# A change to a kernel

A Trainium2 kernel in Tile. Each change is traced through the code before it is run; then its result is given, and at the end why.

## The inputs

From the reference program:

~~~python
D_MODEL = 1024
BATCH = 1
SEQ = 1024
DEPTH = 1
EPS = 1e-6
SSD_HEAD_DIM = 64
D_SSD = D_MODEL
SSD_HEADS = D_SSD // SSD_HEAD_DIM
SSD_GROUPS = 2
SSD_STATE = 128
CONV_K = 4
SSD_CHUNK = 128
CONV_CH = D_SSD + 2 * SSD_GROUPS * SSD_STATE
ATTN_HEAD_DIM = 64
D_ATTN = D_MODEL
ATTN_Q_HEADS = D_ATTN // ATTN_HEAD_DIM
ATTN_KV_HEADS = 2
Q_PER_KV = ATTN_Q_HEADS // ATTN_KV_HEADS
D_KV = ATTN_KV_HEADS * ATTN_HEAD_DIM
WINDOW = 128
ATTN_SCALE = ATTN_HEAD_DIM ** -0.5
D_MIX = D_SSD + D_ATTN
SPLITS = (D_SSD,
          D_SSD + CONV_CH,
          D_SSD + CONV_CH + SSD_HEADS,
          D_SSD + CONV_CH + SSD_HEADS + D_ATTN,
          D_SSD + CONV_CH + SSD_HEADS + D_ATTN + D_KV)
IN_DIM = D_SSD + CONV_CH + SSD_HEADS + D_ATTN + 2 * D_KV
MOE_GROUPS = 8
EXPERTS_PER_GROUP = 8
N_EXPERTS = MOE_GROUPS * EXPERTS_PER_GROUP
TOP_K = 2
D_FF_EXPERT = D_MODEL // 2
MOE_BLOCK = 128
kernel_name = "hymba_ssd_swa_sink_hmoe_block"
_drawn_inputs = setup_inputs
def setup_inputs(seed: int = 0) -> dict:
    key = jax.random.key(seed)
    ks = jax.random.split(key, 20)
    f32 = jnp.float32
    nrm = lambda k, shp, sc: jax.random.normal(k, shp, f32) * sc
    dt0 = jnp.exp(jax.random.uniform(ks[5], (DEPTH, SSD_HEADS), f32)
                  * (math.log(0.1) - math.log(1e-3)) + math.log(1e-3))
    return {
        "x": nrm(ks[0], (BATCH, SEQ, D_MODEL), 1.0),
        "norm_mix": 1.0 + nrm(ks[1], (DEPTH, D_MODEL), 0.02),
        "w_in": nrm(ks[2], (DEPTH, D_MODEL, IN_DIM), D_MODEL ** -0.5),
        "conv_w": nrm(ks[3], (DEPTH, CONV_K, CONV_CH), CONV_K ** -0.5),
        "conv_b": nrm(ks[4], (DEPTH, CONV_CH), 0.02),
        "dt_bias": dt0 + jnp.log(-jnp.expm1(-dt0)),
        "a_log": jnp.log(jax.random.uniform(ks[6], (DEPTH, SSD_HEADS), f32, 1.0, 16.0)),
        "d_skip": 1.0 + nrm(ks[7], (DEPTH, SSD_HEADS), 0.02),
        "ssd_norm": 1.0 + nrm(ks[8], (DEPTH, D_SSD), 0.02),
        "attn_sinks": nrm(ks[9], (DEPTH, ATTN_Q_HEADS), 0.5),
        "attn_norm": 1.0 + nrm(ks[10], (DEPTH, D_ATTN), 0.02),
        "w_out": nrm(ks[11], (DEPTH, D_MIX, D_MODEL), D_MIX ** -0.5),
        "norm_ffn": 1.0 + nrm(ks[12], (DEPTH, D_MODEL), 0.02),
        "w_router_group": nrm(ks[13], (DEPTH, D_MODEL, MOE_GROUPS), D_MODEL ** -0.5),
        "w_router_expert": nrm(ks[14], (DEPTH, D_MODEL, N_EXPERTS), D_MODEL ** -0.5),
        "w_gate": nrm(ks[15], (DEPTH, N_EXPERTS, D_MODEL, D_FF_EXPERT), D_MODEL ** -0.5),
        "w_up": nrm(ks[16], (DEPTH, N_EXPERTS, D_MODEL, D_FF_EXPERT), D_MODEL ** -0.5),
        "w_down": nrm(ks[17], (DEPTH, N_EXPERTS, D_FF_EXPERT, D_MODEL), D_FF_EXPERT ** -0.5),
        "norm_final": 1.0 + nrm(ks[18], (D_MODEL,), 0.02),
    }
def setup_inputs(seed=0):
    import zlib
    import numpy as np
    out = dict(_drawn_inputs(seed))
    spreads = {}
    factors = {'conv_b': 2.998,
     'd_skip': 5.121,
     'ssd_norm': 3.961,
     'attn_sinks': 6.396,
     'attn_norm': 3.609,
     'norm_ffn': 3.287,
     'norm_final': 2.905}
    for name, (base, spread) in spreads.items():
        noise = np.random.default_rng([zlib.crc32(name.encode()), seed]).standard_normal(out[name].shape)
        drawn = base * np.exp(spread * noise) if base else spread * noise
        out[name] = __import__('jax').numpy.asarray(drawn.astype(out[name].dtype))
    for name, factor in factors.items():
        out[name] = (out[name] * factor).astype(out[name].dtype)
    return out
~~~

## The kernel

This version passes the check below. Parts that the changes do not touch are left out, as marked.

~~~python
from contextlib import ExitStack
import concourse.bass as bass
import concourse.tile as tile
from concourse import mybir
from concourse.bass import ds
from concourse.masks import make_identity
F32 = mybir.dt.float32
F32R = mybir.dt.float32r
BF16 = mybir.dt.bfloat16
I32 = mybir.dt.int32
AF = mybir.ActivationFunctionType
OP = mybir.AluOpType
AX = mybir.AxisListType
PSUM = bass.MemoryType.PSUM
DRAM = bass.MemoryType.DRAM
EPS = 1e-6
D = 1024
SEQ = 1024
HALF = 512
NCH = 4
# ... lines 21 to 26 left out
SLOTS = 64
GCAP = 192
ROWS = (128, GCAP - 128)
REC = 19
NOV = 24
NEG = -1.0e30
FAR = 8192.0
# ... lines 34 to 36 left out
SLOT = ({"x": (9, 10), "xn": (0, 1, 2, 3), "att": (4, 5, 6, 7), "ssd": (8, 9, 10, 0), "o": (1, 2), "hq": 3},
        {"x": (8, 9), "xn": (4, 5, 6, 7), "att": (3, 1, 2, 0), "ssd": (8, 9, 10, 4), "o": (5, 6), "hq": 7})
ORDER = [(2 * n + e, i) for n in range(NEXP // 2) for i in range(6) for e in range(2)]
ROOM = (None,) * 9 + (8, 9, 3, 1, 2, 0, 10, 4, 5, 6, 7) + (None,) * 1
class Block:
    def __init__(self, ctx, tc, a, out):
        self.ctx, self.tc, self.nc, self.a, self.out = ctx, tc, tc.nc, a, out
    def constants(self):
        nc, tc = self.nc, self.tc
        per, fp = self.per, self.fp
        dram = self.ctx.enter_context(tc.tile_pool(name="dram", bufs=1, space=DRAM))
        self.prm = per.tile([128, C_ALL], F32, name="prm")
# ... lines 49 to 51 left out
        self.ident = per.tile([128, 128], F32, name="ident")
        make_identity(nc, self.ident)
        self.incl = fp.tile([128, 128], F32, name="incl")
        nc.gpsimd.affine_select(out=self.incl, in_=self.ones, pattern=[[1, 128]], base=0,
                                channel_multiplier=-1, compare_op=OP.is_ge, fill=0.0)
        self.nsink = fp.tile([128, 16], F32, name="nsink")
        nc.vector.tensor_scalar(self.nsink, self.prm[:, C_SINK:C_SINK + 16], -1.0, None, op0=OP.mult)
        self.before = per.tile([128, 128], BF16, name="before")
        nc.gpsimd.affine_select(out=self.before, in_=self.ones, pattern=[[1, 128]], base=-1,
                                channel_multiplier=-1, compare_op=OP.is_ge, fill=0.0)
        self.ones_b = per.tile([128, 128], BF16, name="ones_b")
        nc.vector.memset(self.ones_b, 1.0)
        self.cur = fp.tile([128, 128], I32, name="cur")
        low = fp.tile([128, 128], F32, name="low", tag="sq", bufs=2)
        nc.gpsimd.affine_select(out=low, in_=self.ones, pattern=[[-1, 128]], base=0,
                                channel_multiplier=1, compare_op=OP.is_ge, fill=0.0)
# ... lines 68 to 72 left out
        self.iota = per.tile([128, 128], F32, name="iota")
        nc.gpsimd.iota(self.iota, pattern=[[1, 128]], base=0, channel_multiplier=0,
                       allow_small_or_imprecise_dtypes=True)
        self.down8 = per.tile([128, 8], F32, name="down8")
        nc.vector.tensor_scalar(self.down8, self.iota[:, 0:8], -1.0, 8.0, op0=OP.mult, op1=OP.add)
# ... lines 78 to 82 left out
        self.rec = per.tile([128, 8, REC], F32, name="rec")
        nc.gpsimd.memset(self.rec, 0.0)
        nc.gpsimd.iota(self.rec[:, :, 0], pattern=[[128, 8]], base=-int(FAR), channel_multiplier=1,
                       allow_small_or_imprecise_dtypes=True)
        self.void = per.tile([128, 2, REC], F32, name="void")
        nc.gpsimd.memset(self.void, 0.0)
        nc.gpsimd.iota(self.void[:, :, 1], pattern=[[128, 2]], base=-int(FAR), channel_multiplier=1,
                       allow_small_or_imprecise_dtypes=True)
        nc.gpsimd.memset(self.void[:, :, 3:11], -1.0)
# ... lines 92 to 97 stand in the diff
        self.hbuf = dram.tile([SEQ, D], F32, name="hbuf")
        self.recs_ov = dram.tile([NOV * SLOTS, REC], F32, name="recs_ov")
        self.acs_d = [dram.tile([64, 128], F32, name=f"acs_d{i}") for i in range(2)]
    def constants_late(self):
        nc = self.nc
        self.wr = self.wp.tile([128, 8, 72], F32, name="wr")
        self.tc.keep_in_program_order(nc.scalar.dma_start(self.wr, self.a["w_router"]))
        nc.vector.tensor_tensor(self.wr, self.wr,
                                self.prm[:, C_GFFN:C_GFFN + 8, None].to_broadcast([128, 8, 72]),
                                op=OP.mult)
        n = NOV * SLOTS // 128
# ... lines 109 to 118 left out
    def half_unit(self, src):
# ... lines 120 to 124 left out
        nc.scalar.activation(hi, raw, AF.Copy)
        nc.gpsimd.tensor_tensor(lo, raw, hi.bitcast(F32), op=OP.subtract)
        return hi, lo
    def pe(self, mm):
        return self.tc.keep_in_program_order(mm)
    def pieces_ahead(self, sources, n=2):
        ready = []
        for src in sources:
            ready.append(self.half_unit(src))
            if len(ready) > n:
                yield ready.pop(0)
        yield from ready
    def mm_steps(self, ps, w, acts, first, last):
        h, l = w
        nk = len(acts)
        for k in range(nk):
            for part in range(2):
                self.pe(self.nc.tensor.matmul(ps, h[:, k, :], acts[k][:, part, :],
                                              start=first and k == part == 0, stop=False))
                yield
        for k in range(nk):
            self.pe(self.nc.tensor.matmul(ps, l[:, k, :], acts[k][:, 0, :], start=False,
                                          stop=last and k == nk - 1))
            yield
    def mm(self, ps, w, acts, first, last):
# ... lines 150 to 164 left out
    def rooms_in(self, hf):
# ... lines 166 to 169 left out
        self.squares = self.fp.tile([128, HALF], F32, name="xsq", tag="gsq", bufs=1)
# ... lines 171 to 184 left out
    def norm_row(self):
        out = {}
        steps = self.scale_steps(self.squares, D, "row0", out, 0)
# ... lines 188 to 215 left out
    def projections(self, units, x, out):
        ready = self.pieces_ahead([self.a["w_in"][u, j] for u in units for j in range(2)])
        for u in units:
            ps = self.ps_a.tile([128, HALF], F32, name="acc")
            for j in range(2):
                steps = self.mm_steps(ps, next(ready), x[4 * j:4 * j + 4], j == 0, j == 1)
# ... lines 222 to 226 left out
        ps = self.ps_a.tile([128, HALF], F32, name="acc")
# ... lines 228 to 232 left out
    def keep_warm(self, pool, n):
        ps = pool.tile([128, 128], F32, name="warm", tag="t" if pool is not self.ps_m else "m")
        for _ in range(n):
            self.tc.keep_in_program_order(
                self.nc.tensor.matmul(ps, self.ident, self.ident, start=True, stop=True))
    def conv(self, ps, ct, dst, hf):
# ... lines 239 to 248 left out
        acc = dst
# ... lines 250 to 257 left out
        nc.vector.scalar_tensor_tensor(dst, th, 1.0, acc, op0=OP.add, op1=OP.mult)
    def prepare_ssd(self, hf):
        nc = self.nc
        fp = self.fp
        ps = self.ps_a.tile([128, HALF], F32, name="acc")
# ... lines 263 to 273 left out
        nc.scalar.activation(dtT, ps if hf else dtT, AF.Identity, bias=self.prm[:, C_DTB:C_DTB + 1])
        yield
        pt = self.ps_m.tile([128, 64], F32, name="m")
# ... lines 277 to 323 left out
        rows = fp.tile([64, 128], F32, name="rows", bufs=1)
        nc.vector.tensor_copy(rows, pr)
        nc.scalar.dma_start(self.acs_d[hf], rows)
    def prepare_bc(self):
# ... lines 328 to 330 left out
        for g in range(2):
# ... lines 332 to 337 left out
            pt = self.ps_m.tile([128, NCH, 128], F32, name="m")
# ... lines 339 to 412 left out
    def add_square(self, acc, u, first, eng=None):
# ... lines 414 to 420 left out
    def scale_row(self, acc, n, name, columns=False):
        row = self.wp.tile([128, HALF], F32, name=name, bufs=1)
        ps = self.ps_m.tile([128, HALF], F32, name="m")
# ... lines 424 to 443 left out
        ps = self.ps_m.tile([128, HALF], F32, name="m")
# ... lines 445 to 456 left out
        rows[key] = row
        yield
    def attention_pair(self, hf, i, q):
# ... lines 460 to 483 left out
        nc.vector.tensor_reduce(m, T, axis=AX.X, op=OP.min)
        den = fp.tile([128, 2, NCH], F32, name="den", bufs=1)
        for b in range(NCH):
            for h in range(2):
                nc.scalar.activation(T[:, h, b, :], T[:, h, b, :], AF.Exp, bias=m[:, h, b:b + 1], scale=-1.0,
                                     accum_out=den[:, h, b:b + 1])
# ... lines 490 to 496 left out
        for bp in range(2):
            pt = self.ps_m.tile([128, 4, 128], F32, name="m")
# ... lines 499 to 534 left out
    def mixer(self, hf):
# ... lines 536 to 539 left out
        att, ssd, rows = [], [], {}
        slots = SLOT[hf]
# ... lines 542 to 589 left out
        def values():
            pt = self.ps_m.tile([128, NCH, 128], F32, name="m")
# ... lines 592 to 614 left out
        def play(stream, length, events):
            at = 0
# ... lines 617 to 624 left out
        first = 24 * (len(units) - 24)
        at = lambda u: 24 * (u - units[0])
        prep, bc = self.prepare_ssd(hf), self.prepare_bc()
# ... lines 628 to 633 left out
        A = {}
# ... lines 635 to 644 left out
        events += [(at(6) + 26, step(bc)), (at(6) + 32, step(bc)), (early + 70, lambda: load(0)),
                   (early + 71, lambda: next(dec[0]))]
        events += [(at(7) + 10, lambda: scores(0)), (at(7) + 22, lambda: next(A[0]))]
        play(stream, first + 72, sorted(events, key=lambda e: e[0]))
        G = {}
        for i in range(PAIRS):
            def heads(i=i):
                G[i] = self.ssd_pair(i, xs[i], zs[i])
                next(G[i])
            def scanned(i=i):
                next(G[i])
                gated(i, self.u, self.col(C_GSSD, i))
            def summed(i=i):
                next(A[i])
                attended(i, self.o.rearrange("p c l -> p (c l)"))
            events = [(10, step(A[i])), (18, step(A[i])), (20, step(A[i])), (21, lambda i=i: next(dec[i])),
                      (28, summed), (30, heads), (42, lambda i=i: next(G[i])), (62, scanned)]
            if i + 1 < PAIRS:
                events += [(34, lambda i=i: scores(i + 1)), (46, lambda i=i: next(A[i + 1])),
                           (50, lambda i=i: load(i + 1)), (66, lambda i=i: next(dec[i + 1]))]
                if i == 4:
                    first_row = self.scale_steps(self.gsq0, 512, "row0", rows, 0)
                    events += [(26, step(first_row)), (44, step(first_row))]
                length = 72
            else:
                last = [self.scale_steps(asq, D, "row2", rows, 2)]
                events += [(48, step(last[0])), (60, step(last[0])),
                           (94, lambda: last.append(self.scale_steps(self.gsq, 512, "row1", rows, 1))),
                           (94, lambda: next(last[1]))]
# ... lines 674 to 677 left out
            if i + 1 == PAIRS:
                self.last_row = last[1]
            if i == 3:
                self.gsq0 = self.gsq
    def project_out(self, hf):
        nc, wp = self.nc, self.wp
        ssd, att, rows = self.mix
        slots = SLOT[hf]
        sl = slice(hf * HALF, hf * HALF + HALF)
        xs = self.a["xT"].rearrange("(p m) t -> m p t", m=8)
        lg = self.ps_s.tile([128, NCH, 72], F32, name="s")
        ss = wp.tile([128, NCH, 8], F32, name="ss", bufs=1)
        ot = [self.slot(n).bitcast(F32) for n in slots["o"]]
        hqt = self.slot(slots["hq"]).bitcast(F32)
# ... lines 692 to 694 left out
        def out_of(m):
            o = ot[m // 4][:, m // 2 % 2, m % 2, :]
            for c in range(NCH):
                self.pe(nc.tensor.matmul(lg[:, c, :], o[:, c * 128:(c + 1) * 128], self.wr[:, m, :],
                                         start=m == 0 and c == 0, stop=m == 7, skip_group_check=True))
            pt = self.ps_m.tile([128, NCH, 128], F32, name="m")
# ... lines 701 to 707 stand in the diff
            dst = self.hbuf[sl, m * 128:(m + 1) * 128].rearrange("(c p) d -> p c d", p=128)
            nc.scalar.dma_start(dst, hq)
        row = None
        for part in (0, 2, 1):
            if part == 2:
                yield self
# ... lines 714 to 717 left out
            if part == 1 and hf == 0:
                self.norm_rooms(1)
            for m in range(8):
                if part == 2 and m == 1:
                    next(self.last_row)
                ps = self.ps_a.tile([128, HALF], F32, name="acc")
                if part == 0:
                    yield from self.mm_steps(ps, next(ready), ssd[:4], True, True)
                elif part == 1:
                    for n, _ in enumerate(self.mm_steps(ps, next(ready), ssd[4:], True, True)):
                        if n == 7 and m:
                            out_of(m - 1)
                else:
                    for j in range(2):
                        for _ in self.mm_steps(ps, next(ready), att[4 * j:4 * j + 4], j == 0, j == 1):
                            pass
                o = ot[m // 4][:, m // 2 % 2, m % 2, :]
                if part == 0:
                    nc.sync.dma_start(o, xs[m, :, sl])
                if part == 1:
                    t = self.tp.tile([128, HALF], F32, name="otmp", tag="sq", bufs=2)
                else:
                    t = hqt[:, m // 2 % 2, m % 2, :]
                with self.tc.high_priority():
                    nc.vector.tensor_tensor(t, ps, rows[part], op=OP.mult)
# ... lines 743 to 748 stand in the diff
                            self.add_square(self.squares, self.x[k], k == 0, nc.gpsimd)
                    if m == 4:
                        row = self.norm_row()
                        next(row)
                    if m == 5:
                        next(row)
                    if m > 4:
                        for k in range(*{5: (0, 3), 6: (3, 6), 7: (6, 8)}[m]):
                            self.norm_scale(k)
                elif part == 1:
                    self.norm_split(m, nc.gpsimd)
# ... lines 760 to 771 stand in the diff
        def t3(name, n):
            return wp.tile([128, NCH, n], F32, name=name, bufs=1)
        def bc(x, n):
            return x.to_broadcast([128, NCH, n])
        def first_max(x, one, top):
            nc.vector.tensor_reduce(top, x, axis=AX.X, op=OP.max)
            c = t3("fm", 8)
            nc.vector.tensor_tensor(c, x, bc(top, 8), op=OP.is_equal)
            nc.vector.tensor_tensor(c, c, self.down8[:, None, :].to_broadcast([128, NCH, 8]), op=OP.mult)
            idx = t3("fi", 1)
            nc.vector.tensor_reduce(idx, c, axis=AX.X, op=OP.max)
            nc.vector.tensor_tensor(one, self.down8[:, None, :].to_broadcast([128, NCH, 8]), bc(idx, 8),
                                    op=OP.is_equal)
            return idx
        def own_group(dst, x64):
            w = wp.tile([128, NCH, 8, 8], F32, name="own", bufs=1)
            nc.vector.tensor_tensor(w, x64.rearrange("p c (g e) -> p c g e", g=8),
                                    oneg[:, :, :, None].to_broadcast([128, NCH, 8, 8]), op=OP.mult)
            nc.vector.tensor_reduce(dst, w.rearrange("p c g e -> p c e g"), axis=AX.X, op=OP.add)
        half = slice(NCH * hf, NCH * hf + NCH)
# ... lines 792 to 813 stand in the diff
            self.pe(nc.tensor.matmul(rk, self.ones_b,
                                     self.member[0][:, c, None, :].to_broadcast([128, NCH, 72]),
                                     start=c == 0, stop=False, skip_group_check=True))
        self.pe(nc.tensor.matmul(rk, self.before, A, start=hf == 0, stop=False, skip_group_check=True))
        for c in range(NCH - 1):
            self.pe(nc.tensor.matmul(rk[:, c + 1:, :], self.ones_b,
# ... lines 820 to 837 stand in the diff
        nc.vector.tensor_reduce(s1, ss, axis=AX.X, op=OP.add)
        self.rsqrt(s1, s1, D)
        pe = t3("pe", 8)
        nc.vector.tensor_tensor(pe, Lg, bc(topg, 8), op=OP.subtract)
        nc.vector.tensor_tensor(pe, pe, bc(s1, 8), op=OP.mult)
        nc.scalar.activation(pe, pe, AF.Exp)
        pg = t3("pg", 1)
        nc.vector.tensor_reduce(pg, pe, axis=AX.X, op=OP.add)
        nc.vector.reciprocal(pg, pg)
        nc.vector.tensor_tensor(v2, v2, v1, op=OP.subtract)
        nc.vector.tensor_tensor(v2, v2, s1, op=OP.mult)
        nc.scalar.activation(v2, v2, AF.Exp)
        nc.vector.tensor_scalar(v1, v2, 1.0, None, op0=OP.add)
        nc.vector.reciprocal(v1, v1)
        nc.vector.tensor_tensor(v1, v1, pg, op=OP.mult)
        nc.vector.tensor_tensor(v2, v2, v1, op=OP.mult)
        gate = rec[:, :, 11:19]
        nc.vector.tensor_tensor(gate, one1, bc(v1, 8), op=OP.mult)
        nc.vector.tensor_tensor(g2, one2, bc(v2, 8), op=OP.mult)
        nc.vector.tensor_tensor(gate, gate, g2, op=OP.add)
        nc.vector.tensor_tensor(self.over[:, half, :], oneg, bc(bad, 8), op=OP.mult)
    def run(self):
        tc, ctx = self.tc, self.ctx
        self.per = ctx.enter_context(tc.tile_pool(name="per", bufs=1))
# ... lines 862 to 865 left out
        self.ps_s = dense.enter_context(tc.tile_pool(name="ps_s", bufs=2, space=PSUM))
        self.ps_m = dense.enter_context(tc.tile_pool(name="ps_m", bufs=4, space=PSUM))
        front = ExitStack()
        self.fp = front.enter_context(tc.tile_pool(name="front", bufs=1))
# ... lines 870 to 875 left out
        self.tp = self.fp
        for _ in self.out_part:
# ... lines 878 to 881 left out
        self.tp = dense.enter_context(tc.tile_pool(name="late", bufs=1, side="right"))
        for _ in self.out_part:
# ... lines 884 to 888 left out
    def load(self, e, i, queue=None):
        n = self.nw % len(ROOM)
        self.nw += 1
        if ROOM[n] is None:
# ... lines 893 to 907 left out
    def prefetch(self, part, m):
        have = {0: 0, 2: m, 1: 9 + m // 2, 3: len(ROOM) - 3}[part]
        while len(self.chunks) < have:
            self.load(*ORDER[self.nw], self.nc.sync)
    def weights(self, e, i):
        while len(self.chunks) < 2:
            self.load(e, 2 * i + len(self.chunks))
        a, b = self.chunks.pop(0), self.chunks.pop(0)
        return [t.rearrange("p (a n) -> p a n", a=2 if i == 2 else 4) for t in (a, b)]
    def record_sums(self, pool, tag, ps, g, t, q, halves):
        nc, n = self.nc, ROWS[t]
        for half in halves:
            at = self.place[:, NCH * half:NCH * half + NCH]
            if g or t:
                at = pool.tile([128, NCH], F32, name="at", bufs=4)
                nc.vector.tensor_scalar(at, self.place[:, NCH * half:NCH * half + NCH],
                                        -float(g * GCAP + 128 * t), None, op0=OP.add)
            oh = pool.tile([128, NCH, n], F32, name=f"roh{t}", tag=tag or f"roh{t}", bufs=2 if tag == "xe" else 1)
            nc.vector.tensor_tensor(oh, self.iota[:, None, :n].to_broadcast([128, NCH, n]),
                                    at[:, :, None].to_broadcast([128, NCH, n]), op=OP.is_equal)
            yield
            for c in range(NCH):
                self.tc.keep_in_program_order(
# ... lines 931 to 940 stand in the diff
                pass
            nc.vector.tensor_tensor(self.ahead[q, t, :], ps[q, t, :], self.void[q, t, :], op=OP.add)
    def records(self, g):
        nc, mp = self.nc, self.mp
        ps = self.ps_t.tile([128, 2, REC], F32, name="t")
        rt = mp.tile([128, 2, REC], F32, name="rt", bufs=3)
        idx = mp.tile([128, 2], I32, name="idx", bufs=3)
        for t, n in enumerate(ROWS):
            q = slice(0, n)
            yield from self.record_sums(mp, "xe" if t and not g else "ye", ps, g, t, q, (0, 1) if g else (1,))
            base = self.void[q, t, :] if g else self.ahead[q, t, :]
            with self.tc.high_priority():
                nc.vector.tensor_tensor(rt[q, t, :], ps[q, t, :], base, op=OP.add)
            nc.vector.tensor_scalar(idx[q, t:t + 1], rt[q, t, 0:1], FAR, None, op0=OP.add)
        self.recs[g] = rt, idx
    def weave(self, main, *others):
        n = 0
        others = list(others)
        for _ in main:
            n += 1
            if n % 3 == 0 and others:
                if next(others[0], self) is self:
                    others.pop(0)
        for o in others:
            for _ in o:
                pass
    def slots(self, n):
        nc, mp = self.nc, self.mp
        g, pr = divmod(n, 4)
        rt = self.recs[g][0]
        oh = mp.tile([128, 2, 2, SLOTS], F32, name="oh", bufs=1)
        for t, rows in enumerate(ROWS):
            q, shape = slice(0, rows), [rows, 2, SLOTS]
            nc.vector.tensor_tensor(oh[q, t], self.iota[q, None, :SLOTS].to_broadcast(shape),
                                    rt[q, t, 3 + 2 * pr:5 + 2 * pr, None].to_broadcast(shape), op=OP.is_equal)
        return n, rt, oh
    def slot_infos(self, n, rt, oh):
        nc, mp = self.nc, self.mp
        pr = n % 4
        ps = self.ps_t.tile([128, REC], F32, name="t")
        for t, rows in enumerate(ROWS):
            q = slice(0, rows)
            self.pe(nc.tensor.matmul(ps, oh[q, t].rearrange("p e s -> p (e s)"), rt[q, t, :],
                                     start=t == 0, stop=t == 1))
        idx = mp.tile([128, 1], I32, name="sidx", bufs=3)
        nc.vector.tensor_scalar(idx, ps[:, 0:1], FAR, None, op0=OP.add)
        info = mp.tile([128, 3], F32, name="info", bufs=3)
        nc.vector.tensor_scalar(info[:, 0:1], ps[:, 1:2], FAR, None, op0=OP.add)
        nc.vector.tensor_copy(info[:, 1:2], ps[:, 2:3])
        for e in range(2):
            own = slice(SLOTS * e, SLOTS * e + SLOTS)
            c = 11 + 2 * pr + e
            nc.vector.tensor_scalar(info[own, 2:3], ps[own, c:c + 1], 2.0, None, op0=OP.mult)
        GT = mp.tile([128, GCAP], F32, name="GT", bufs=2)
        nc.vector.tensor_scalar(GT, self.rowno, info[:, 0:1], 0.5, op0=OP.is_equal, op1=OP.mult)
        return idx, info, GT
    def gather(self, n, idx):
        self.nc.gpsimd.indirect_dma_start(
            out=self.xg[n % 2], out_offset=None, in_=self.hbuf,
            in_offset=bass.IndirectOffsetOnAxis(ap=idx, axis=0),
            bounds_check=SEQ - 1, oob_is_err=False)
    def channels(self, n, xe, k4):
        nc = self.nc
        ps = self.ps_t.tile([128, 4, 2 * SLOTS], F32, name="t")
# ... lines 1005 to 1011 left out
        return self.mp.tile([128, 8, 2 * SLOTS], F32, name="xe", bufs=2)
    def piece(self, a):
        if not self.chunks:
            self.load(*ORDER[self.nw])
        return self.chunks.pop(0).rearrange("p (a n) -> p a n", a=a)
# ... lines 1017 to 1019 left out
    def pair_in(self, xe, ps):
        for h in range(2):
            w = [self.piece(4) for _ in range(2)]
            for k in range(4):
                for e in range(2):
                    self.pe(self.nc.tensor.matmul(
                        ps[64 * e:64 * e + 64, :], xe[:, 4 * h + k, SLOTS * e:SLOTS * e + SLOTS],
                        w[e][:, k, :], start=h == k == 0, stop=h == 1 and k == 3))
                yield
    def gate_act(self, pg, info):
        sh = self.mp.tile([128, 2, FF], F32, name="sh", bufs=1)
        self.nc.scalar.activation(sh[:, 0], pg, AF.Silu, scale=info[:, 1:2])
        return sh
    def hidden(self, sh, pu, info):
        nc = self.nc
        hid = sh[:, 1].rearrange("q (c p) -> q c p", c=4)
        for j in range(2):
            cols = slice(256 * j, 256 * j + 256)
            nc.vector.scalar_tensor_tensor(hid[:, 2 * j:2 * j + 2, :],
                                           pu[:, cols].rearrange("q (p a) -> q a p", a=2), info[:, 1:2],
                                           sh[:, 0, cols].rearrange("q (p a) -> q a p", a=2),
                                           op0=OP.mult, op1=OP.mult)
        return hid
    def hidden_rows(self, hid):
        nc = self.nc
        pt = self.ps_t.tile([128, 4, 128], F32, name="t")
        for c in range(4):
            self.pe(nc.tensor.transpose(pt[:, c, :], hid[:, c, :], self.ident))
        hT = self.mp.tile([128, 4, 128], F32, name="hTe", bufs=1)
        for j in range(2):
            nc.vector.tensor_copy(hT[:, 2 * j:2 * j + 2], pt[:, 2 * j:2 * j + 2])
        return hT
    def pair_out(self, n, hT, info):
        nc, mp = self.nc, self.mp
        ps = [self.bank() for _ in range(2)]
        for j in range(2):
            w = [self.piece(2) for _ in range(2)]
            for a in range(2):
                for half in range(2):
                    for e in range(2):
                        self.pe(nc.tensor.matmul(ps[half][64 * e:64 * e + 64, :],
                                                 hT[:, 2 * j + a, 64 * e:64 * e + 64],
                                                 w[e][:, a, 512 * half:512 * half + 512],
                                                 start=j == a == 0, stop=j == a == 1))
        y = mp.tile([128, D], F32, name="ye", tag="ye", bufs=1)
        for half, o in enumerate(self.halves(self.xg[n % 2])):
            v = lambda t: t.rearrange("q (p k) -> q p k", k=8)
            nc.vector.scalar_tensor_tensor(v(y[:, 512 * half:512 * half + 512]), v(ps[half]), info[:, 2:3], o,
                                           op0=OP.mult, op1=OP.add)
# ... lines 1069 to 1081 stand in the diff
        for t, rows in enumerate(ROWS):
# ... lines 1083 to 1089 stand in the diff
        for w, half in ((wg, 0), (wu, 1)):
            for k in range(8):
                for j in range(2):
                    nc.tensor.matmul(pg[64 * j:64 * j + 64, half, :], x[:, k, :],
                                     w[k // 4][:, k % 4, 256 * j:256 * j + 256], start=k == 0, stop=k == 7)
        sil = mp.tile([128, 256], F32, name="sil", tag="goh", bufs=1)
        nc.scalar.activation(sil, pg[:, 0, :], AF.Silu)
        hid = mp.tile([128, 2, 128], F32, name="hid", bufs=1)
        nc.vector.tensor_tensor(hid, sil.rearrange("q (p a) -> q a p", a=2),
                                pg[:, 1, :].rearrange("q (p a) -> q a p", a=2), op=OP.mult)
        pt = self.ps_t.tile([128, 2, 2, SLOTS], F32, name="t")
        for a in range(2):
            nc.tensor.transpose(pt[:, a].rearrange("p j s -> p (j s)"), hid[:, a, :], self.ident)
        hT = mp.tile([128, 2, 2, SLOTS], F32, name="hTe", bufs=2)
        nc.vector.tensor_copy(hT, pt)
        return hT
    def expert_out(self, hT, wd):
        pd = self.ps_d.tile([128, 512], F32, name="d")
        for n in range(4):
            j, a = divmod(n, 2)
            for half in range(2):
                self.nc.tensor.matmul(pd[64 * half:64 * half + 64, :], hT[:, a, j, :],
                                      wd[j][:, a, 512 * half:512 * half + 512], start=n == 0, stop=n == 3)
        return pd
    def halves(self, h):
        o = h.rearrange("q (k p) -> q p k", k=8)
        return o[:, 0:64, :], o[:, 64:128, :]
    def scatter(self, dst, idx, src, n, group):
        st = self.nc.gpsimd.indirect_dma_start(
            out=dst, out_offset=bass.IndirectOffsetOnAxis(ap=idx, axis=0), in_=src, in_offset=None,
            bounds_check=n - 1, oob_is_err=False)
# ... lines 1121 to 1133 stand in the diff
        small = nc.vector if last else nc.gpsimd
        small.tensor_tensor(r, r, s[q, 1:2], op=OP.add)
        nc.scalar.activation(r, r, AF.Sqrt, bias=self.eps[q], scale=1.0 / D)
        nc.vector.reciprocal(r, r)
        nc.scalar.activation(y[q, 0:512], y[q, 0:512], AF.Copy, scale=r)
        if last:
            nc.vector.tensor_scalar(y[q, 512:1024], y[q, 512:1024], r, None, op0=OP.mult)
        else:
            nc.scalar.activation(y[q, 512:1024], y[q, 512:1024], AF.Copy, scale=r)
        self.scatter(self.out, idx, y[q], SEQ, self.stores)
    def experts(self, ctx):
        nc, tc = self.nc, self.tc
        self.mp = ctx.enter_context(tc.tile_pool(name="mp", bufs=1, side="right", reuse_waits="tile"))
        self.ps_t = ctx.enter_context(tc.tile_pool(name="ps_t", bufs=2, space=PSUM))
        self.ps_c = ctx.enter_context(tc.tile_pool(name="ps_c", bufs=1, space=PSUM))
        self.ps_w = ctx.enter_context(tc.tile_pool(name="ps_w", bufs=1, space=PSUM))
        mp = self.mp
        self.xg = [mp.tile([128, D], F32, name=f"xg{i}") for i in range(2)]
        for h in self.xg:
            nc.gpsimd.memset(h, 0.0)
        self.rowno = mp.tile([128, GCAP], F32, name="rowno")
        nc.gpsimd.iota(self.rowno, pattern=[[1, GCAP]], base=0, channel_multiplier=0,
                       allow_small_or_imprecise_dtypes=True)
        self.warm = mp.tile([1, 1], F32, name="warm")
# ... lines 1158 to 1187 stand in the diff
            self.weave(self.pair_in(xe, pu), *([self.records(g + 2)] if pr == 1 and g + 2 < GROUPS else []))
            todo = self.slots(n + 2) if n + 2 < pairs else None
            hid = self.hidden(sh, pu, info)
            if n + 1 < pairs:
                xe = self.xe_tile()
                self.channels(n + 1, xe, 0)
            hT = self.hidden_rows(hid)
            if n + 1 < pairs:
                self.channels(n + 1, xe, 4)
            else:
                tc.keep_in_program_order(nc.scalar.activation(self.warm, self.warm, AF.Sqrt))
            if todo:
                toks[n + 2] = self.slot_infos(*todo)
            if before and pr == 0:
                self.finish(*before[:2])
                tc.keep_in_program_order(nc.scalar.activation(self.warm, self.warm, AF.Silu))
            y = self.pair_out(n, hT, info)
            if pr == 0:
                a0, a1, a2 = [self.ps_c.tile([128, 512], F32, name=f"c{i}") for i in range(3)]
                acc = [(a0, a1), (a2[0:64], a2[64:128])]
            if pr == 0 and g == 1:
                self.overflow_table()
            before = (n, acc, GT, y)
        self.combine(*before)
        self.finish(*before[:2])
    def overflow_table(self):
        nc, mp = self.nc, self.mp
        def t(name, *n, dt=F32):
            nonlocal used
            size, at = 1, used
# ... lines 1218 to 1220 left out
            v = room[:, at:used] if dt == F32 else room[:, at:used].bitcast(dt)[:, :size]
# ... lines 1222 to 1224 left out
        room = mp.tile([128, 1024], F32, name="room", tag="xe", bufs=2)
# ... lines 1226 to 1232 left out
        rk = self.ps_t.tile([128, 9, 8], F32, name="t")
        nc.tensor.matmul(rk, self.ones_b, cum, start=True, stop=False, skip_group_check=True)
        nc.tensor.matmul(rk[:, :8, :], self.before, ob, start=False, stop=True, skip_group_check=True)
        R = t("oR", 9, 8)
        nc.vector.tensor_copy(R, rk)
        lim = t("olim", 16)
        nc.gpsimd.iota(lim, pattern=[[SLOTS, 16]], base=0, channel_multiplier=0,
# ... lines 1240 to 1245 left out
        nc.vector.tensor_reduce(nb, more, axis=AX.X, op=OP.add)
# ... lines 1247 to 1256 left out
        nc.vector.tensor_reduce(dst, row, axis=AX.X, op=OP.add)
        nc.vector.tensor_scalar(dst, dst, FAR, None, op0=OP.add)
# ... lines 1259 to 1263 left out
        nc.gpsimd.iota(num, pattern=[[1, NOV]], base=0, channel_multiplier=0,
                       allow_small_or_imprecise_dtypes=True)
# ... lines 1266 to 1269 left out
        nc.vector.tensor_reduce(gid, past, axis=AX.X, op=OP.add)
        nc.vector.tensor_copy(self.ovt[:, 0:NOV], gid[0:1, :])
        nc.vector.tensor_copy(self.ovt[:, NOV:NOV + 1], base[0:1, 8:9])
    def overflow(self):
        nc, tc = self.nc, self.tc
        mp = self.mp = self.ctx.enter_context(tc.tile_pool(name="ovp", bufs=1, side="right"))
        self.ps_g = self.ctx.enter_context(tc.tile_pool(name="po_g", bufs=2, space=PSUM))
        self.ps_d = self.ctx.enter_context(tc.tile_pool(name="po_d", bufs=2, space=PSUM))
        self.ps_t = self.ctx.enter_context(tc.tile_pool(name="po_t", bufs=2, space=PSUM))
        blocks = nc.values_load(self.ovt[0:1, NOV:NOV + 1], min_val=0, max_val=NOV)
        with tc.For_i(0, blocks, 1) as i:
# ... lines 1281 to 1285 left out
            idx = mp.tile([64, 1], I32, name="oidx", bufs=1)
# ... lines 1287 to 1295 left out
            for k in range(8):
                pt = self.ps_t.tile([128, SLOTS], F32, name="t")
# ... lines 1298 to 1312 left out
                             mp.tile([64, 512], F32, name="junk", bufs=1), True)
# ... lines 1314 to 1316 left out
def host_layout(v):
# ... lines 1318 to 1320 left out
    cols = []
# ... lines 1322 to 1334 left out
    rows = np.concatenate([np.arange(1024)] + [1024 + pair(i) for i in range(8)])
# ... lines 1336 to 1378 left out
~~~

## The check

Each version is built for the chip and then run in the instruction-level simulator with its race detector on. The run must end, and the outputs must be finite and agree with the reference within bounds. A version can fail by a data race, a semaphore race, a deadlock, NaN or inf, wrong values, a read of memory that it has not written, or a refusal by the build. The simulator fills memory that was never written with NaN and refuses most reads of bytes that still belong to an earlier tile. Tile gives a tile its slot at its first write; tiles of one tag take their slots in the order in which the code first writes them, while other ready work may be reordered; a deadlock over slots is found when the kernel is built.

## Change 1, to the kernel above

~~~diff
--- before.py
+++ after.py
@@ -92,6 +92,7 @@
         self.eps = per.tile([128, 1], F32, name="eps")
         nc.vector.memset(self.eps, EPS)
         self.place = per.tile([128, 8], F32, name="place")
+        self.first = per.tile([128, 8, 2], F32, name="first")
         self.over = per.tile([128, 8, 8], F32, name="over")
         self.ovt = per.tile([1, NOV + 1], I32, name="ovt")
         self.ov_stores = []
@@ -701,7 +702,10 @@
             for c in range(NCH):
                 self.pe(nc.tensor.transpose(pt[:, c, :], o[:, c * 128:(c + 1) * 128], self.ident))
             hq = hqt[:, m // 2 % 2, m % 2, :].rearrange("p (c l) -> p c l", l=128)
-            nc.vector.tensor_copy(hq, pt)
+            if m == 7:
+                nc.scalar.activation(hq, pt, AF.Copy)
+            else:
+                nc.vector.tensor_copy(hq, pt)
             for c in range(NCH):
                 junk = wp.tile([128, 128], F32, name="junk", bufs=1)
                 nc.scalar.activation(junk, pt[:, c, :], AF.Square, accum_out=ss[:, c, m:m + 1])
@@ -743,6 +747,8 @@
                 nc.vector.tensor_tensor(o, o, t, op=OP.add)
                 if hf == 1:
                     self.prefetch(part, m)
+                    if part == 1 and m == 4:
+                        self.records_ahead()
                 elif part == 2:
                     if m < 4:
                         for k in (2 * m, 2 * m + 1):
@@ -760,12 +766,17 @@
         out_of(7)
         if hf == 1:
             self.prefetch(3, 0)
-            self.records_ahead()
         steps = self.route(hf, lg, ss)
         next(steps)
         if hf == 0:
             self.finish_route = lambda: next(steps, None)
         else:
+            next(steps)
+            ps = self.ps_s.tile([128, 1], F32, name="s")
+            self.first_sums(self.tp, 1, ps)
+            self.first_idx = self.per.tile([128, 1], I32, name="first_idx")
+            with self.tc.high_priority():
+                nc.vector.scalar_tensor_tensor(self.first_idx, ps, FAR, self.ahead_no, op0=OP.add, op1=OP.add)
             next(steps, None)
     def route(self, hf, lg, ss):
         nc, wp = self.nc, self.wp
@@ -792,22 +803,21 @@
         rec = self.rec[:, half, :]
         Lg, Le = lg[:, :, 0:8], lg[:, :, 8:72]
         oneg, topg = t3("oneg", 8), t3("topg", 1)
-        gsel = t3("gsel", 1)
-        gi = first_max(Lg, oneg, topg)
         lin, one1, one2 = t3("lin", 8), t3("one1", 8), t3("one2", 8)
         v1, v2 = t3("v1", 1), t3("v2", 1)
-        own_group(lin, Le)
-        nc.vector.tensor_scalar(gsel, gi, -float(GCAP), 8.0 * GCAP, op0=OP.mult, op1=OP.add)
-        first_max(lin, one1, v1)
-        nc.vector.scalar_tensor_tensor(lin, one1, NEG, lin, op0=OP.mult, op1=OP.add)
-        first_max(lin, one2, v2)
         loc = t3("loc", 8)
-        nc.vector.tensor_tensor(loc, one1, one2, op=OP.add)
         A = self.member[hf]
-        nc.vector.tensor_tensor(A[:, :, 0:64].rearrange("p c (g e) -> p c g e", g=8),
-                                oneg[:, :, :, None].to_broadcast([128, NCH, 8, 8]),
-                                loc[:, :, None, :].to_broadcast([128, NCH, 8, 8]), op=OP.mult)
-        nc.vector.tensor_copy(A[:, :, 64:72], oneg)
+        with self.tc.high_priority():
+            gi = first_max(Lg, oneg, topg)
+            own_group(lin, Le)
+            first_max(lin, one1, v1)
+            nc.vector.scalar_tensor_tensor(lin, one1, NEG, lin, op0=OP.mult, op1=OP.add)
+            first_max(lin, one2, v2)
+            nc.vector.tensor_tensor(loc, one1, one2, op=OP.add)
+            nc.vector.tensor_tensor(A[:, :, 0:64].rearrange("p c (g e) -> p c g e", g=8),
+                                    oneg[:, :, :, None].to_broadcast([128, NCH, 8, 8]),
+                                    loc[:, :, None, :].to_broadcast([128, NCH, 8, 8]), op=OP.mult)
+            nc.vector.tensor_copy(A[:, :, 64:72], oneg)
         yield
         rk = self.ps_m.tile([128, NCH, 72], F32, name="m")
         for c in range(NCH * hf):
@@ -820,18 +830,25 @@
                                      A[:, c, None, :].to_broadcast([128, NCH - 1 - c, 72]),
                                      start=False, stop=c == NCH - 2, skip_group_check=True))
         if hf == 1:
-            self.keep_warm(self.ps_m, 8)
-        g2 = t3("g2", 8)
+            self.keep_warm(self.ps_m, 4)
+        gsel, g2, rg, bad = t3("gsel", 1), t3("g2", 8), t3("rg", 1), t3("bad", 1)
         pos = rec[:, :, 3:11]
-        own_group(lin, rk[:, :, 0:64])
-        nc.vector.scalar_tensor_tensor(pos, lin, 1.0, loc, op0=OP.add, op1=OP.mult)
-        rg = t3("rg", 1)
-        nc.vector.tensor_tensor(g2, rk[:, :, 64:72], oneg, op=OP.mult)
-        nc.vector.tensor_reduce(rg, g2, axis=AX.X, op=OP.add)
-        bad = t3("bad", 1)
-        nc.vector.tensor_reduce(bad, pos, axis=AX.X, op=OP.max)
-        nc.vector.tensor_scalar(bad, bad, float(SLOTS) + 0.5, None, op0=OP.is_ge)
-        nc.vector.scalar_tensor_tensor(bad, rg, float(GCAP) - 0.5, bad, op0=OP.is_ge, op1=OP.max)
+        behind = nc.vector.tensor_scalar(gsel, gi, -float(GCAP), 8.0 * GCAP, op0=OP.mult, op1=OP.add)
+        if hf == 1:
+            self.pe(behind)
+        with self.tc.high_priority():
+            own_group(lin, rk[:, :, 0:64])
+            nc.vector.scalar_tensor_tensor(pos, lin, 1.0, loc, op0=OP.add, op1=OP.mult)
+            nc.vector.tensor_tensor(g2, rk[:, :, 64:72], oneg, op=OP.mult)
+            nc.vector.tensor_reduce(rg, g2, axis=AX.X, op=OP.add)
+            nc.vector.tensor_reduce(bad, pos, axis=AX.X, op=OP.max)
+            nc.vector.tensor_scalar(bad, bad, float(SLOTS) + 0.5, None, op0=OP.is_ge)
+            nc.vector.scalar_tensor_tensor(bad, rg, float(GCAP) - 0.5, bad, op0=OP.is_ge, op1=OP.max)
+            one0 = t3("one0", 1)
+            nc.vector.scalar_tensor_tensor(one0, bad, 0.5, oneg[:, :, 0:1], op0=OP.is_lt, op1=OP.mult)
+            nc.vector.tensor_tensor(self.first[:, half, :], pos[:, :, 0:2], bc(one0, 2), op=OP.mult)
+        if hf == 1:
+            yield
         nc.vector.tensor_tensor(rg, gsel, rg, op=OP.add)
         nc.vector.scalar_tensor_tensor(self.place[:, half, None], bad, FAR, rg, op0=OP.mult, op1=OP.add)
         s1 = rec[:, :, 2:3]
@@ -931,10 +948,24 @@
                     nc.tensor.matmul(ps[q, t, :], oh[:, c, :], self.rec[:, NCH * half + c, :],
                                      start=half == halves[0] and c == 0,
                                      stop=half == halves[-1] and c == NCH - 1))
+    def first_sums(self, pool, half, ps):
+        nc = self.nc
+        oh = pool.tile([128, NCH, 2, SLOTS], F32, name="oh0", tag="roh0" if pool is self.tp else "xe",
+                       bufs=1 if pool is self.tp else 2)
+        with self.tc.high_priority():
+            nc.vector.tensor_tensor(oh, self.iota[:, None, None, 1:SLOTS + 1].to_broadcast([128, NCH, 2, SLOTS]),
+                                    self.first[:, NCH * half:NCH * half + NCH, :, None]
+                                    .to_broadcast([128, NCH, 2, SLOTS]), op=OP.is_equal)
+        for c in range(NCH):
+            self.pe(nc.tensor.matmul(ps, oh[:, c].rearrange("p e s -> p (e s)"),
+                                     self.rec[:, NCH * half + c, 0:1], start=c == 0, stop=c == NCH - 1))
     def records_ahead(self):
         nc = self.nc
         ps = self.ps_s.tile([128, 2, REC], F32, name="s")
         self.ahead = self.per.tile([128, 2, REC], F32, name="ahead")
+        self.first_sums(self.tp, 0, ps[:, 0, 0:1])
+        self.ahead_no = self.per.tile([128, 1], F32, name="ahead_no")
+        nc.vector.tensor_copy(self.ahead_no, ps[:, 0, 0:1])
         for t, n in enumerate(ROWS):
             q = slice(0, n)
             for _ in self.record_sums(self.tp, None, ps, 0, t, q, (0,)):
@@ -1069,13 +1100,11 @@
         return y
     def combine(self, n, acc, GT, y):
         pr = n % 4
-        at = 0
-        for t, rows in enumerate(ROWS):
-            for half in range(2):
-                self.pe(self.nc.tensor.matmul(acc[t][half], GT[:, at:at + rows],
+        for half in range(2):
+            for t, rows in enumerate(ROWS):
+                self.pe(self.nc.tensor.matmul(acc[t][half], GT[:, 128 * t:128 * t + rows],
                                               y[:, 512 * half:512 * half + 512],
                                               start=pr == 0, stop=pr == 3))
-            at += rows
     def finish(self, n, acc):
         g = n // 4
         last = g + 1 == GROUPS
@@ -1083,7 +1112,7 @@
             done = self.mp.tile([128, D], F32, name="done", tag="xe" if t else "ye", bufs=2 if t else 1)
             self.finish_rows([o.rearrange("q (p k) -> q p k", k=8) for o in acc[t]],
                              self.recs[g][1][:rows, t:t + 1], slice(0, rows), done,
-                             self.mp.tile([128, 512], F32, name="junk", bufs=1), last)
+                             self.mp.tile([128, 512], F32, name="junk", bufs=1), last, last and t == 1)
     def expert_hidden(self, x, wg, wu):
         nc, mp = self.nc, self.mp
         pg = self.ps_g.tile([128, 2, 256], F32, name="g")
@@ -1121,13 +1150,17 @@
         for other in group:
             self.tc.declare_no_dep(st.ins, other.ins, reason="rows of other tokens")
         group.append(st)
-    def finish_rows(self, parts, idx, q, y, junk, last):
+    def finish_rows(self, parts, idx, q, y, junk, last, squares=False):
         nc, mp = self.nc, self.mp
         s = mp.tile([128, 2], F32, name="sfin", bufs=2)
         for h, o in enumerate(parts):
             cols = slice(512 * h, 512 * h + 512)
-            nc.scalar.activation(junk[q].rearrange("q (p k) -> q p k", k=8), o, AF.Square,
-                                 accum_out=s[q, h:h + 1])
+            if squares:
+                nc.vector.scalar_tensor_tensor(y[q, cols].rearrange("q (p k) -> q p k", k=8), o, 1.0, o,
+                                               op0=OP.mult, op1=OP.mult, accum_out=s[q, h:h + 1])
+            else:
+                nc.scalar.activation(junk[q].rearrange("q (p k) -> q p k", k=8), o, AF.Square,
+                                     accum_out=s[q, h:h + 1])
             nc.vector.tensor_tensor(y[q, cols].rearrange("q (p k) -> q p k", k=8), o,
                                     self.gfin[q, cols].rearrange("q (p k) -> q p k", k=8), op=OP.mult)
         r = s[q, 0:1]
@@ -1158,30 +1191,39 @@
         nc.vector.memset(self.warm, 1.0)
         self.stores, self.recs = [], {}
         self.nbank = 0
+        self.gather(0, self.first_idx)
         for _ in self.records(0):
             pass
-        self.keep_warm(self.ps_t, 2)
-        toks = {0: self.slot_infos(*self.slots(0))}
-        self.gather(0, toks[0][0])
+        toks = {}
         while self.nw < len(ROOM):
             self.load(*ORDER[self.nw], nc.gpsimd)
         self.gfin = mp.tile([128, D], F32, name="gfin")
         nc.scalar.dma_start(self.gfin, self.a["gfin"][None].to_broadcast([128, D]))
         nc.vector.memset(self.ovt, 0)
-        toks[1] = self.slot_infos(*self.slots(1))
         xe = self.xe_tile()
         for k4 in (0, 4):
             self.channels(0, xe, k4)
+        def first_slots():
+            for n in range(2):
+                toks[n] = self.slot_infos(*self.slots(n))
+                yield
+            self.gather(1, toks[1][0])
+            yield from self.records(1)
         pairs = 4 * GROUPS
         acc, before = None, None
         for n in range(pairs):
             g, pr = divmod(n, 4)
-            _, info, GT = toks.pop(n)
-            if n + 1 < pairs:
+            if 0 < n < pairs - 1:
                 self.gather(n + 1, toks[n + 1][0])
             pg = self.bank()
-            self.weave(self.pair_in(xe, pg), *([self.records(1)] if n == 0 else []))
-            if before:
+            gate = self.pair_in(xe, pg)
+            if n + 1 == pairs:
+                for _ in range(4):
+                    next(gate)
+                self.combine(*before)
+            self.weave(gate, *([first_slots()] if n == 0 else []))
+            _, info, GT = toks.pop(n)
+            if before and n + 1 < pairs:
                 self.combine(*before)
             sh = self.gate_act(pg, info)
             pu = self.bank()
~~~

### Trace

1. Hunks in order.
   - `constants`: new `per` tile `first` [128,8,2].
   - `out_of`: the m=7 evacuation of `pt` (tag "m") moves to ScalarE.
   - `project_out`: `records_ahead()` moves from after `out_of(7)` to part 1, m=4, hf=1. After the route's second `next`, a "s" tile [128,1], `first_sums` and `first_idx` are added.
   - `route`, first part: `high_priority`; the `gsel` operation, which reads `gi`, leaves this part.
   - `route`, second part: `gsel` is written after the rank matmuls, under `self.pe(behind)` for hf=1. New `one0` and `first`, and a second yield for hf=1.
   - `first_sums` and `records_ahead`: one-hot in tag "roh0", matmuls into `ps[:, 0, 0:1]`, then `ahead_no`.
   - `combine`: loop order swapped.
   - `finish`/`finish_rows`: squares on VectorE for the last group's t=1.
   - `experts`: early `gather(0, first_idx)`, `first_slots` woven into pair 0, and `combine` moved into the last gate.

2. `first`: columns 0:4 are written by route(0), 4:8 by route(1), through `self.first[:, half, :]`. `first_sums(..., 0, ...)` at m=4 of hf=1 reads columns 0:4. The rest of route(0) runs when `finish_route` is called, and that call is in left-out lines; nothing printed contradicts an earlier call. `one0` multiplies [128,4,1] by `oneg[:, :, 0:1]`, which is legal in SBUF.

3. Are the numbers in `first_idx` right? `rec` column 0 is token - 8192. A slot filled by half 0 gives `ahead_no` = token - 8192 and half-1 sum 0; adding FAR gives the token. An empty slot gives 8192, beyond `SEQ - 1`, and is skipped over the zeroed `xg`. The one-hot compares with iota 1..64 because `pos` is one-based, whereas `slots` compares with 0..63 after `void` adds -1. The two agree. `scalar_tensor_tensor(self.first_idx, ps, FAR, self.ahead_no` has a single PSUM input.

4. PSUM tag "s", bufs=2: `lg`(1), the ahead `ps`, then the [128,1] `ps`. Is the third stuck behind `lg`, whose last reader `tensor_tensor(pe, Lg, ...)` comes after the last `next`? The ahead tile's readers (`ahead_no` and the `self.ahead` adds) all precede the third tile and do not depend on it. Slots come from a free pool, so that slot serves. Inside the ahead tile, `first_sums` ends its group before `record_sums` starts on the same columns, and the `ahead_no` read lies between them as a tracked dependency.

5. "roh0", bufs=1: `oh0` is 4*2*64*4 = 2048 bytes and `roh0` is 4*128*4 = 2048 bytes. Each is consumed by its own matmuls before the next is written, so it closes.

6. `route`, first part, traced for tile lifetimes. `first_max` makes `idx = t3("fi", 1)`, and `t3` gives `wp.tile(..., name=name, bufs=1)`: one slot for all tiles named "fi". Trips in one route:
   - fi#1 is `gi`, written by `tensor_reduce(idx, c, ...)` on `Lg`.
   - fi#2 comes from `first_max(lin, one1, v1)`.
   - fi#3 comes from `first_max(lin, one2, v2)`.

   Before the change, the last reader of fi#1 was `tensor_scalar(gsel, gi, ...)`, placed ahead of fi#2. Now that reader stands after `yield`, the rank matmuls and `keep_warm`. The first write of fi#2 must wait for the release of fi#1, hence for `behind`.

7. Does that block hf=0? There `behind` is an unconstrained VectorE operation whose only input is `gi`. Ready work may be reordered, so it can run ahead of fi#2's write and free the slot. No cycle for hf=0.

8. For hf=1: `if hf == 1: self.pe(behind)`, where `pe` returns `self.tc.keep_in_program_order(mm)`. What holds `behind`? Kept instructions before it are the `rk` matmuls and the four `keep_warm` matmuls. `matmul(rk, self.before, A, ...)` reads `A`. `A` is written from `loc`, `loc` from `one1` and `one2`, and those through `bc(idx, 8)` from fi#2 and fi#3. The candidate cycle is:
   - fi#2's write waits for the release of fi#1;
   - that release waits for `behind`;
   - `behind`, kept in order, waits for the `rk` matmuls;
   - the matmuls wait for `A`, hence for fi#2.

9. How far does the order reach? If it holds an instruction behind everything earlier on its own engine, fi#2's write is itself an earlier VectorE operation and the cycle is shorter. If it spans kept instructions of all engines, step 8 stands. If it orders kept instructions of one engine alone, `behind` would be free, because no other kept VectorE instruction is printed.
   The uses `keep_in_program_order(nc.scalar.activation(self.warm, self.warm, AF.Sqrt))` and the Silu one bear on this. Those two are already ordered by the data in `self.warm`, so keeping them has a purpose only against other instructions. The first two readings fit this; both give a cycle. The implementation is not printed, so this is strong but not certain.

10. `finish_rows` with `squares`: `o` comes from `acc[t]`, here `a2[0:64]` and `a2[64:128]`, both `ps_c` PSUM. `scalar_tensor_tensor(y..., o, 1.0, o, ...)` passes two PSUM tensor inputs. The Trainium skill's PSUM page says VectorE takes at most one, and that with two the chip reads the second as zeros without an error. The sums of squares for t=1 of the last group would then be 0 and the scale about 1/sqrt(EPS): finite, wrong rows. Whether the builder refuses it or the simulator models it is not shown. This is a second fault, met at tracing if refused, otherwise only in a run.

11. `out_of(7)` on ScalarE: `pt` is read from PSUM and `hq` written in SBUF as fp32, which is legal; the Square operations that follow are on the same engine. It closes.

12. `combine` order: GT columns are 0:128 for t=0 and 128:192 for t=1, the same ranges as before. Each accumulator gets start at pr=0 and stop at pr=3. The two halves of `a2` sit on partitions 0-63 and 64-127, different quadrants, so one `start` does not clear the other's bits.

13. `experts`: `gather(0, first_idx)` comes after the `xg` memsets and reads `hbuf` after its tracked stores. For n=0, `toks.pop(0)` follows the weave, which drains `first_slots`, so `toks[0]` and `toks[1]` exist; `gather(1, ...)` is issued in there and `0 < n` avoids a repeat. At n=31 the `pair_in` generator has 8 yields, so four `next` calls leave four, and `combine` is not called twice.

14. Ranking. The single "fi" slot, with `gi` now read after two later "fi" tiles and that read held in program order, closes a wait cycle in route(1). It is found while the kernel is being built, before any value is computed. The two-PSUM square comes next and shows only in a run unless a builder check catches it. The forecast is a deadlock over the "fi" slot; the main doubt is the exact reach of `keep_in_program_order`.

Verdict before the run: it deadlocks (chance of passing: 20 in 100).

### Result

The version was refused by the build.

~~~text
AssertionError: scalar_tensor_tensor: in0 and in1 cannot both be in PSUM; an instruction reads at most one non-scalar input from PSUM (copy one to SBUF first)
  line 904, in run: self.experts(moe)
  line 1254, in experts: self.finish(*before[:2])
  line 1113, in finish: self.finish_rows([o.rearrange("q (p k) -> q p k", k=8) for o in acc[t]],
  line 1159, in finish_rows: nc.vector.scalar_tensor_tensor(y[q, cols].rearrange("q (p k) -> q p k", k=8), o, 1.0, o,
~~~

## Trying a fix

Step 10 found it: in the last group's t=1, `finish_rows` passes `o`, a half of the PSUM tile `a2`, as both in0 and in1 of `scalar_tensor_tensor`. The message refuses that pair. One factor must come from SBUF; `y` is free until the `gfin` product overwrites it.

~~~diff
--- before.py
+++ after.py
@@ -1157,5 +1157,7 @@
             cols = slice(512 * h, 512 * h + 512)
             if squares:
-                nc.vector.scalar_tensor_tensor(y[q, cols].rearrange("q (p k) -> q p k", k=8), o, 1.0, o,
+                v = y[q, cols].rearrange("q (p k) -> q p k", k=8)
+                nc.vector.tensor_copy(v, o)
+                nc.vector.scalar_tensor_tensor(v, v, 1.0, o,
                                                op0=OP.mult, op1=OP.mult, accum_out=s[q, h:h + 1])
             else:
~~~

The squares stay on VectorE with one PSUM and one SBUF input, in fp32, and no tile is added. The in-place write names the same elements as its input. The refusal came before scheduling, so the cycle of steps 6 to 8 over the single "fi" slot, with `behind` kept in program order, is still untested. It is the main risk, and `accum_out` summing as expected is a smaller one. Chance of passing: 42 in 100.

The patched version passed the check.

The run confirms that one PSUM input and one SBUF input satisfy the builder and that no cycle over the "fi" slot exists; the patched version was not run on a chip. The patch cures the fault and keeps the squares on VectorE. It gives up nothing of the change, but adds one `tensor_copy` per half. The copy could instead go into `junk`, at the price of sharing that slot with t=0.

## Why change 1 failed

The deciding rule is the message's own, and the Trainium skill's PSUM page gives the same limit for VectorE. Before the change these lines were protected because the ScalarE `activation` with `AF.Square` takes `o` as its one tensor input. The `tensor_tensor` that follows pairs `o` with `self.gfin`, an `mp` tile in SBUF, so it was legal throughout.

On a chip. The build refuses this version, so no program exists and nothing reaches a chip.

The trace in hindsight. Step 10 found the real fault, but left open whether the builder refuses it, and step 14 ranked it second as something that "shows only in a run unless a builder check catches it". Two PSUM inputs of this `scalar_tensor_tensor` are rejected when the instruction is issued, during tracing, whereas scheduling is done on leaving the TileContext. Step 10 itself said "met at tracing if refused", so it should have come first.

Steps 8, 9 and 14 forecast a cycle over the one "fi" slot. The patched version keeps `self.pe(behind)`, `gi` and the `first_max` calls unchanged and passes, so that cycle does not exist. Step 9 guessed the reach of `keep_in_program_order` from the `self.warm` activations, which do not settle it: what they are kept in order against is not printed, and by step 9's own account the two readings it preferred would close the cycle that the pass rules out. The reading that it set aside, order among kept instructions of one engine, leaves `behind` free and fits the pass; which reading holds is not printed.

To carry over. When a change moves a square from a one-input ScalarE activation to a two-input VectorE operation, trace both tensor inputs back to their pool: two tensor inputs in PSUM, whether one tile passed twice or two tiles, are refused by the builder. Rank such a refusal, met while the code is traced, above a deadlock over slots that rests on an unprinted ordering rule.
